# Reordering of the mixer's attention start, conv-gate, out-projection and weight-split schedule, with a matching move of one adaLN column in the first phase

A Trainium2 kernel in raw Bass, reviewed for correctness before it was run.

## The reference

~~~python
import jax, jax.numpy as jnp
from jax import lax
import numpy as np
D_MODEL = 1024
BATCH = 1
SEQ = 1024
DEPTH = 1
CHUNK = 64
LEFT_CHUNKS = 8
BAND = (LEFT_CHUNKS + 1) * CHUNK
D_MIX = D_MODEL
D_ATTN = D_MIX // 2
D_CONV = D_MIX - D_ATTN
HEAD_DIM = 64
N_HEADS = D_ATTN // HEAD_DIM
CONV_GROUPS = 8
CONV_WIDTH = 3
MAX_REL = 128
N_REL = 2 * MAX_REL + 1
D_FF = 2816
N_SUB = 3
FFN_RES = 0.5
EPS = 1e-6
NEG_INF = -1e30
kernel_name = "hybrid_chunked_attn_shortconv_macaron_adaln"
def rms_norm(x, g):
    xf = x.astype(jnp.float32)
    y = xf * lax.rsqrt(jnp.mean(xf * xf, axis=-1, keepdims=True) + EPS)
    return (y * g.astype(jnp.float32)).astype(x.dtype)
def adaln_pre(x, g, shift, scale):
    return rms_norm(x, g) * (1.0 + scale[:, None, :]) + shift[:, None, :]
def swiglu(h, w_gu, w_down):
    gu = h @ w_gu
    g, u = jnp.split(gu, 2, axis=-1)
    return (jax.nn.silu(g) * u) @ w_down
def chunked_rel_attention(q, k, v, rel_bias):
    B, S, H, Dh = q.shape
    nc = S // CHUNK
    pad = LEFT_CHUNKS * CHUNK
    k_pad = jnp.pad(k, ((0, 0), (pad, 0), (0, 0), (0, 0)))
    v_pad = jnp.pad(v, ((0, 0), (pad, 0), (0, 0), (0, 0)))
    q_chunks = q.reshape(B, nc, CHUNK, H, Dh).transpose(1, 0, 2, 3, 4)
    a = jnp.arange(CHUNK)[:, None]
    j = jnp.arange(BAND)[None, :]
    rel_idx = jnp.clip(j - pad - a, -MAX_REL, MAX_REL) + MAX_REL
    bias = rel_bias[:, rel_idx].astype(jnp.float32)
    sm_scale = HEAD_DIM ** -0.5
    def one_chunk(args):
        i, qc = args
        start = i * CHUNK
        kb = lax.dynamic_slice_in_dim(k_pad, start, BAND, axis=1)
        vb = lax.dynamic_slice_in_dim(v_pad, start, BAND, axis=1)
        s = jnp.einsum('bqhd,bkhd->bhqk', qc, kb,
                       preferred_element_type=jnp.float32) * sm_scale + bias
        key_pos = start - pad + jnp.arange(BAND)
        s = jnp.where((key_pos >= 0)[None, None, None, :], s, NEG_INF)
        p = jax.nn.softmax(s, axis=-1)
        return jnp.einsum('bhqk,bkhd->bqhd', p.astype(vb.dtype), vb)
    out = lax.map(one_chunk, (jnp.arange(nc), q_chunks))
    return out.transpose(1, 0, 2, 3, 4).reshape(B, S, H, Dh)
def causal_depthwise_conv(u, w_conv, b_conv):
    ch = u.shape[-1]
    y = lax.conv_general_dilated(
        u, w_conv[:, None, :].astype(u.dtype), window_strides=(1,),
        padding=[(CONV_WIDTH - 1, 0)], dimension_numbers=('NWC', 'WIO', 'NWC'),
        feature_group_count=ch)
    return y + b_conv
def hybrid_mixer(h, w_in, q_norm_g, k_norm_g, rel_bias, w_conv, b_conv,
                 g_attn_out, g_conv_out, w_out):
    B, S, _ = h.shape
    proj = h @ w_in
    q, k, v, xc, gate_b, gate_c = jnp.split(
        proj, [D_ATTN, 2 * D_ATTN, 3 * D_ATTN, 3 * D_ATTN + D_CONV,
               3 * D_ATTN + 2 * D_CONV], axis=-1)
    q = rms_norm(q.reshape(B, S, N_HEADS, HEAD_DIM), q_norm_g)
    k = rms_norm(k.reshape(B, S, N_HEADS, HEAD_DIM), k_norm_g)
    v = v.reshape(B, S, N_HEADS, HEAD_DIM)
    y_attn = chunked_rel_attention(q, k, v, rel_bias).reshape(B, S, D_ATTN)
    y_conv = gate_b * causal_depthwise_conv(gate_c * xc, w_conv, b_conv)
    y = jnp.concatenate([rms_norm(y_attn, g_attn_out), rms_norm(y_conv, g_conv_out)], axis=-1)
    return y @ w_out
def setup_inputs(seed: int = 0) -> dict:
    key = jax.random.key(seed)
    ks = jax.random.split(key, 24)
    f32 = jnp.float32
    D, L = D_MODEL, DEPTH
    nrm = lambda k, shape, s: jax.random.normal(k, shape, f32) * s
    return {
        "x": nrm(ks[0], (BATCH, SEQ, D), 1.0),
        "c": nrm(ks[1], (BATCH, D), 1.0),
        "w_ada": nrm(ks[2], (L, D, N_SUB * 3 * D), 0.1 * D ** -0.5),
        "b_ada": nrm(ks[3], (L, N_SUB * 3 * D), 0.01),
        "g_norm": 1.0 + nrm(ks[4], (L, N_SUB, D), 0.02),
        "w_ffn1_in": nrm(ks[5], (L, D, 2 * D_FF), D ** -0.5),
        "w_ffn1_out": nrm(ks[6], (L, D_FF, D), D_FF ** -0.5),
        "w_in": nrm(ks[7], (L, D, 3 * D_ATTN + 3 * D_CONV), D ** -0.5),
        "q_norm_g": 1.0 + nrm(ks[8], (L, HEAD_DIM), 0.02),
        "k_norm_g": 1.0 + nrm(ks[9], (L, HEAD_DIM), 0.02),
        "rel_bias": nrm(ks[10], (L, N_HEADS, N_REL), 0.2),
        "w_conv": nrm(ks[11], (L, CONV_WIDTH, D_CONV), CONV_WIDTH ** -0.5),
        "b_conv": nrm(ks[12], (L, D_CONV), 0.01),
        "g_attn_out": 1.0 + nrm(ks[13], (L, D_ATTN), 0.02),
        "g_conv_out": 1.0 + nrm(ks[14], (L, D_CONV), 0.02),
        "w_out": nrm(ks[15], (L, D_MIX, D), D_MIX ** -0.5),
        "w_ffn2_in": nrm(ks[16], (L, D, 2 * D_FF), D ** -0.5),
        "w_ffn2_out": nrm(ks[17], (L, D_FF, D), D_FF ** -0.5),
        "g_final": 1.0 + nrm(ks[18], (L, D), 0.02),
    }
def reference(x, c, w_ada, b_ada, g_norm, w_ffn1_in, w_ffn1_out, w_in, q_norm_g,
              k_norm_g, rel_bias, w_conv, b_conv, g_attn_out, g_conv_out, w_out,
              w_ffn2_in, w_ffn2_out, g_final):
    B = x.shape[0]
    for l in range(DEPTH):
        mod = (jax.nn.silu(c) @ w_ada[l] + b_ada[l]).reshape(B, N_SUB, 3, D_MODEL)
        shift, scale, gate = mod[:, :, 0], mod[:, :, 1], mod[:, :, 2]
        h = adaln_pre(x, g_norm[l, 0], shift[:, 0], scale[:, 0])
        x = x + FFN_RES * (1.0 + gate[:, 0])[:, None, :] * swiglu(h, w_ffn1_in[l], w_ffn1_out[l])
        h = adaln_pre(x, g_norm[l, 1], shift[:, 1], scale[:, 1])
        y = hybrid_mixer(h, w_in[l], q_norm_g[l], k_norm_g[l], rel_bias[l], w_conv[l],
                         b_conv[l], g_attn_out[l], g_conv_out[l], w_out[l])
        x = x + (1.0 + gate[:, 1])[:, None, :] * y
        h = adaln_pre(x, g_norm[l, 2], shift[:, 2], scale[:, 2])
        x = x + FFN_RES * (1.0 + gate[:, 2])[:, None, :] * swiglu(h, w_ffn2_in[l], w_ffn2_out[l])
        x = rms_norm(x, g_final[l])
    return x
_drawn_inputs = setup_inputs
def setup_inputs(seed=0):
    import zlib
    import numpy as np
    out = dict(_drawn_inputs(seed))
    spreads = {}
    factors = {'q_norm_g': 7.396,
     'k_norm_g': 6.485,
     'b_conv': 8.0,
     'g_attn_out': 105.656,
     'g_conv_out': 117.761,
     'g_final': 24.434,
     'rel_bias': 3.398,
     'w_ffn2_in': 4.925,
     'w_ffn2_out': 4.928}
    for name, (base, spread) in spreads.items():
        noise = np.random.default_rng([zlib.crc32(name.encode()), seed]).standard_normal(out[name].shape)
        drawn = base * np.exp(spread * noise) if base else spread * noise
        out[name] = __import__('jax').numpy.asarray(drawn.astype(out[name].dtype))
    for name, factor in factors.items():
        out[name] = (out[name] * factor).astype(out[name].dtype)
    return out
~~~

## The kernel before

This version passed the check below.

Parts that the change does not touch are left out, as marked.

~~~python
from contextlib import ExitStack
import concourse.bass as bass
from concourse import mybir
F32 = mybir.dt.float32
F32R = mybir.dt.float32r
ALU = mybir.AluOpType
ACT = mybir.ActivationFunctionType
P = 128
D = 1024
S = 1024
FF = 2816
HALVES = 2
T = S // HALVES
TT = T // P
KD = D // P
KF = FF // P
DA = D // 2
KA = DA // P
HEADS = 8
HD = 64
CHUNK = 64
LEFT = 8
NBAND = LEFT * CHUNK // P + 1
BANDW = NBAND * P
MAX_REL = 128
EPS = 1e-6
NEG = -1e30
CW = KD * P
RAW = 2
RING = 4
OUT_BLOCKS = (8, 8, 6)
ADA_TILES = 3 * 3 * KD
ADA_FIRST = 20
ADA_GROUP = 4
ADA_SUMS = [(0, 4), (8, 2), (4, 4), (12, 2), (16, 4)]
PHASES = ["ffn", "ffn", "mix", "mix", "ffn", "ffn"]
IN_CHUNKS = {"ffn": 2 * KF, "mix": 24}
OUT_CHUNKS = {"ffn": 3 * KD, "mix": KD}
MIX_V, MIX_QK, MIX_CONV = 0, 4, 12
CHUNK_BASE = [sum(IN_CHUNKS[q] + OUT_CHUNKS[q] for q in PHASES[:p]) for p in range(len(PHASES))]
N_CHUNKS = sum(IN_CHUNKS[q] + OUT_CHUNKS[q] for q in PHASES)
NORM_TILES = [KD, KD, KD, KD, KA, KD, KA, KD, KD, KD]
NORM_OF_PHASE_OUT = [2, 3, 5, 7, 8, 9]
NORM_IN_PHASE = [1, 2, 3, 5, 7, 8]
NORM_CONV = {2: 4, 3: 6}
SM_C, SM_BADA, SM_GN, SM_GF, SM_QG, SM_KG, SM_WC, SM_BC, SM_GC = 0, 8, 80, 104, 112, 113, 114, 126, 130
SM_COLS = 134
# ... lines 48 to 51 left out
def build(nc, xT, w_ada, small, w_f1i, w_f1o, w_mix, w_mo, w_f2i, w_f2o, bias_ext, g_attn, out):
# ... lines 53 to 57 left out
    KB = 1024
    x = at("x", HALVES * KD * T, F32, 0)
    R_H = 32 * KB
    h_hi = at("h_hi", KD * T, F32R, R_H)
    h_lo = at("h_lo", KD * T, F32R, R_H + 16 * KB)
    R_HID = 64 * KB
    hid_hi = at("hid_hi", KF * T, F32R, R_HID)
    hid_lo = at("hid_lo", KF * T, F32R, R_HID + 44 * KB)
    R_W = 152 * KB
# ... lines 67 to 69 left out
    R_T = 192 * KB
# ... lines 71 to 77 left out
    R_S = R_T + 14 * KB
# ... lines 79 to 105 left out
    START = 3
# ... lines 107 to 114 left out
    UW = T + 2
# ... lines 116 to 130 left out
    with ctx:
        pair = [ctx.enter_context(nc.psum_tensor(f"pair{i}", [P, 1024], F32)) for i in range(4)]
        bank = [pair[i // 2][:, (i % 2) * 512:(i % 2 + 1) * 512] for i in range(8)]
        tpair = pair[2]
        STAT, ADAB = 6, 7
        GATE_B = (4, 5, 6, 7)
        def y_bank(qt):
            return bank[7 - qt % 2]
        def sem(name):
            return ctx.enter_context(nc.semaphore(name))
# ... lines 141 to 210 left out
        CREDIT = 4
        block = ctx.enter_context(nc.Block())
        def wc(tap, ct):
            return sm[:, SM_WC + tap * KA + ct:SM_WC + tap * KA + ct + 1]
        def ph(p):
            return CHUNK_BASE[p], IN_CHUNKS[PHASES[p]], PHASES[p]
        J_BASE = {0: 0, 1: KF, 4: 2 * KF, 5: 3 * KF}
        ADA_IN_BASE = {0: ADA_FIRST, 1: ADA_FIRST + KF + KD}
        ADA_OUT_BASE = {0: ADA_FIRST + KF}
        MIX_NO = {2: 0, 3: 1}
        UNITS = TT * HEADS
        CONV_STATS, CONV_SPREAD, CONV_SPLIT = 4, 7, 8
        def spair(s):
            return pair[s % 2]
        def mod_col(sub, part, k):
            return (3 * sub + part) * KD + k
        @block.sync
        def _(sp):
            sp.dma_start(sm[:], small).then_inc(small_in, 16)
            def ada_load(g):
                src = w_ada[bass.ds(g * ADA_GROUP, ADA_GROUP)].rearrange("a p c -> p a c")
                dst = col(ada0, g * ADA_GROUP * CW, ADA_GROUP * CW).rearrange("p (a c) -> p a c", a=ADA_GROUP)
                sp.dma_start(dst, src).then_inc(ada0_in[g], 16)
            def load(n, src, cols, slot):
                if not (isinstance(n, int) and n < RAW):
                    sp.wait_ge(w_ready, n - RAW + 1)
                sp.dma_start(col(raw, slot * CW, cols), src).then_inc(raw_in[slot], 16)
            def chunk_src(w, i):
                return w[bass.ds(i, 1)].rearrange("a p c -> (a p) c")
            HX = KD * T // 2
# ... lines 241 to 392 left out
        def _(act):
# ... lines 394 to 476 left out
            for p in range(len(PHASES)):
# ... lines 478 to 487 left out
                else:
# ... lines 489 to 499 left out
                    def qk_spread(u):
                        g = 8 * mx + u
                        act.wait_ge(qbc_done, g + 1)
                        act.wait_ge(qk_done, g) if g else None
                        nc.scalar.copy(sq[:], bank[5][:]).then_inc(qr_done, 1)
                    for u in range(8):
                        qk_square(u)
# ... lines 507 to 511 left out
                    for c in range(12):
                        if c < 4:
                            act.wait_ge(w_used, b + MIX_CONV + c + 1)
                            nc.scalar.copy(col(cg, c * T, T), bank[c][:]).then_inc(cg_done, 1)
                            if c < 2:
                                qk_spread(6 + c)
                        if c < 8:
                            split_hi(b + RING + MIX_CONV, 0, c)
                    def conv_square(ct):
                        act.wait_ge(yc_done, KA * mx + ct + 1)
                        square(col(yc, ct * T, T), NORM_CONV[p], ct)
                    def conv_part(ct):
                        act.wait_ge(y_tmp, KA * mx + ct + 1)
                        nc.scalar.copy(col(y_hi, (KA + ct) * T, T), tmp[:]).then_inc(y_hi_done, 1)
                    def softmax(s):
                        qt, h = s // HEADS, s % HEADS
# ... lines 528 to 540 left out
                        nc.scalar.activation(sq[:], ytok[:], ACT.Square, accum_out=ssum[:]).then_inc(ysq_done, 1)
                    def y_split(qt):
                        n = TT * mx + qt
                        act.wait_ge(yT_mm, n + 1)
                        yb = y_bank(qt)
                        src = bass.AP(yb[:].tensor, yb[:].offset + P - 1, [list(yb[:].ap[0]), [P, KA], [-1, P]])
                        dst = y_hi[:, 0:KA * T].rearrange("p (t c) -> p t c", t=KA)[:, :, qt * P:(qt + 1) * P]
                        nc.scalar.copy(dst, src).then_inc(ya_hi_done, 1)
                    for s in range(UNITS):
                        if s < KA:
                            conv_square(s)
                        softmax(s)
                        if s < 4:
                            split_hi(b + RING + MIX_CONV, 0, 8 + s)
                        if s == CONV_SPREAD:
                            spread(NORM_CONV[p], col(rstd, (p % 2) * T, T))
                        if 0 <= s - CONV_SPLIT < KA:
                            conv_part(s - CONV_SPLIT)
                        if s % HEADS == 4 and s > HEADS:
                            y_square(s // HEADS - 1)
                        if s % HEADS == 7 and s > HEADS:
                            y_split(s // HEADS - 1)
                    y_square(TT - 1)
# ... lines 564 to 577 left out
        def _(dve):
# ... lines 579 to 582 left out
            nc.vector.memset(acc[:], 0.0).then_inc(acc_done, 1)
            def split_lo(nb, k, c):
                n = nb + c
                slot = n % RING
                dve.wait_ge(w_hi_done, n + 1 + k)
                nc.vector.tensor_tensor(col(w_lo, slot * CW, CW), col(raw, (n % RAW) * CW, CW),
                                        col(w_hi, slot * CW, CW).bitcast(F32), ALU.subtract).then_inc(w_ready, 1)
            def add_square(n, t):
                dve.wait_ge(sq_done, norm_sq(n) + t + 1)
                dve.wait_ge(acc_done, norm_acc(n) + t + 1)
                nc.vector.tensor_tensor(acc[:], acc[:], sq[:], ALU.add).then_inc(acc_done, 1)
            def mean(n):
# ... lines 595 to 600 left out
                nc.vector.tensor_scalar(var[:, 0:TT], bank[STAT][:, 0:TT], 1.0 / width, EPS,
                                        ALU.mult, ALU.add).then_inc(var_done, 1)
                if n < 9:
                    nc.vector.memset(acc[:], 0.0).then_inc(acc_done, 1)
            def h_first(ne, m, sub, hf):
# ... lines 606 to 608 left out
                nc.vector.scalar_tensor_tensor(tmp[:], col(x, (hf * KD + m) * T, T),
                                               a_scale[:, bass.ds(sub * KD + m, 1)], col(rstd, hf * T, T),
                                               ALU.mult, ALU.mult).then_inc(h_tmp, 1)
            def h_second(ne, m, sub):
                dve.wait_ge(h_hi_done, KD * ne + m + 1)
# ... lines 614 to 617 left out
            def link(ins):
                chain[0] += 1
                ins.then_inc(mod_chain, 1)
                dve.wait_ge(mod_chain, chain[0])
            def modulation(sub, parts, k0=0, k1=KD):
                lo, hi = sub * KD + k0, sub * KD + k1
# ... lines 624 to 638 left out
            dve.wait_ge(sc_done, 1)
            nc.vector.tensor_scalar(qg[:], sm[:, SM_QG:SM_QG + 1], HD ** -0.5, None, ALU.mult)
            def ada_first(n, k0, k1):
                f, tiles = ADA_SUMS[n]
                if k0 == 0:
                    dve.wait_ge(ada0_in[f // ADA_GROUP], 16)
                    if n == 2:
                        dve.wait_ge(ada_mm, 8)
                    if n == 4:
                        dve.wait_ge(ada_mm, 18)
                w4 = col(ada0, f * CW, tiles * CW).rearrange("p (a k c) -> p a k c", a=tiles, k=KD)
                dst = {1: col(ada_acc2, 0, 2 * P), 3: col(ada_acc2, 2 * P, 2 * P)}.get(n, ada_acc[:])
                a3 = dst.rearrange("p (a c) -> p a c", a=tiles)
                for k in range(k0, k1):
                    if k == 0:
                        nc.vector.tensor_scalar(a3, w4[:, :, 0, :], s_c[:, 0:1], None, ALU.mult).then_inc(ada_chain, 1)
                    else:
                        dve.wait_ge(ada_chain, KD * n + k)
                        nc.vector.scalar_tensor_tensor(a3, w4[:, :, k, :], s_c[:, k:k + 1], a3,
                                                       ALU.mult, ALU.add).then_inc(ada_chain, 1)
            def add_first(hf, t):
                dve.wait_ge(sq_done, norm_sq(hf) + t + 1)
                dve.wait_ge(acc_done, norm_acc(hf) + t + 1)
                nc.vector.tensor_tensor(acc[:], acc[:], col(start_ring, (t % START) * T, T), ALU.add).then_inc(acc_done, 1)
            def h_some(m0, m1):
                for m in range(m0, m1 + 1):
                    slot = col(start_ring, (m % START) * T, T)
                    if m < m1:
                        if m >= START:
                            dve.wait_ge(h_ready, m - START + 1)
                        nc.vector.scalar_tensor_tensor(slot, col(x, m * T, T), a_scale[:, m:m + 1], col(rstd, 0, T),
                                                       ALU.mult, ALU.mult).then_inc(h_tmp, 1)
                    if m > m0:
                        slot = col(start_ring, ((m - 1) % START) * T, T)
# ... lines 673 to 682 left out
            split_lo(0, 0, 0)
            split_lo(0, 0, 1)
            dve.wait_ge(ada_mm, 8)
            modulation(0, (0, 1), 0, KD // 2)
            dve.wait_ge(rstd_done, 1)
            h_some(0, KD // 2)
            ada_first(2, 0, KD)
            ada_first(3, 0, KD)
            split_lo(0, 0, 2)
            dve.wait_ge(ada_mm, 18)
            modulation(0, (0, 1), KD // 2, KD)
            split_lo(0, 0, 3)
            h_some(KD // 2, KD)
            for t in range(KD):
                add_first(1, t)
            def ffn_in(p, i, jj):
                b, j0 = CHUNK_BASE[p], J_BASE[p]
                jl = j0 + jj
                split_lo(b + RING, 4 * i, 2 * jj)
                dve.wait_ge(gate_done, CREDIT + jl + 1 + 2 * i)
                dve.wait_ge(w_used, b + 2 * jj + 2 + 4 * i)
                dve.wait_ge(hid_done, CREDIT + jl + 2 * i)
                nc.vector.tensor_tensor(tmp[:], sq[:], bank[2 + jj][:], ALU.mult).then_inc(prod_done, 1)
                split_lo(b + RING, 4 * i, 2 * jj + 1)
                dve.wait_ge(hid_hi_done, jl + 1 + 2 * i)
# ... lines 708 to 718 left out
            def final(m, hf, dst):
                nc.vector.scalar_tensor_tensor(col(dst, m * T, T), col(x, (hf * KD + m) * T, T),
                                               sm[:, SM_GF + m:SM_GF + m + 1], col(rstd, hf * T, T),
                                               ALU.mult, ALU.mult).then_inc(out_done, 1)
            def out_tile(p, i, m, last):
                b, nin, kind = ph(p)
# ... lines 725 to 736 left out
                side_second(p, 4 * i + m)
                dve.wait_ge(w_used, n + per + k)
                xt = col(x, (hf * KD + m + 4 * i) * T, T)
                nc.vector.scalar_tensor_tensor(xt, bank[m][:], gate[:, bass.ds(sub * KD + m + 4 * i, 1)], xt,
# ... lines 741 to 744 left out
            for p in range(len(PHASES)):
# ... lines 746 to 748 left out
                if kind == "ffn":
# ... lines 750 to 759 left out
                    if p == 0:
                        dve.wait_ge(ada_rest_mm, ADA_GROUP)
                        dve.wait_ge(ada_mm, ADA_FIRST - ADA_GROUP + KF)
                        modulation(0, (2,))
                        modulation(1, (0, 1))
                    if p == 1:
                        dve.wait_ge(ada_mm, ADA_TILES - ADA_GROUP)
                        modulation(1, (2,))
                        modulation(2, (0, 1, 2))
                    dve.wait_ge(rstd_done, {0: 2, 1: 3, 4: 8, 5: 9}[p])
                else:
                    mx = MIX_NO[p]
# ... lines 772 to 774 left out
                    def qk_mean(u):
# ... lines 776 to 779 left out
                        if u == 0:
                            dve.wait_ge(pow_done, nrm + 1)
                        nc.vector.tensor_scalar(var[:], bank[4][:, 0:8], 1.0 / HD, EPS, ALU.mult, ALU.add)\
                            .then_inc(qvar_done, 1)
                    def qk_scale(u):
                        g, t = 8 * mx + u, u // 2
                        dve.wait_ge(qr_done, g + 1)
                        if u % 2 == 0:
                            dst, gc = col(q_sb, t * T, T), qg[:, 0:1]
                        else:
                            dst, gc = col(k_sb, t * S + mx * T, T), sm[:, SM_KG:SM_KG + 1]
                        nc.vector.scalar_tensor_tensor(dst, bank[u % 4][:], gc, sq[:], ALU.mult, ALU.mult)\
                            .then_inc(qk_done, 1)
                    for u in range(8):
                        split_lo(b + RING + MIX_QK, 0, u)
                        if u >= 1:
                            qk_mean(u - 1)
                        if u >= 2:
                            qk_scale(u - 2)
                    for c in range(12):
                        ct = c % 4
                        if c < 2:
                            if c == 0:
                                qk_mean(7)
                            qk_scale(6 + c)
                        if c < 8:
                            split_lo(b + RING + MIX_CONV, 0, c)
                        ug = col(u_sb, ct * UW, UW)
                        cgt = col(cg, ct * T, T)
                        cv = 4 * (KA * mx + ct)
                        if 4 <= c < 8:
                            if mx == 0:
                                nc.vector.memset(ug[:, 0:2], 0.0).then_inc(halo_done, 1)
                            else:
                                nc.vector.tensor_copy(ug[:, 0:2], halo[:, 2 * ct:2 * ct + 2]).then_inc(halo_done, 1)
                            dve.wait_ge(cg_done, KA * mx + ct + 1)
                            dve.wait_ge(w_used, b + MIX_CONV + c + 1)
                            nc.vector.tensor_tensor(ug[:, 2:UW], bank[ct][:], cgt, ALU.mult).then_inc(cv_chain, 1)
                            dve.wait_ge(halo_done, 2 * KA * mx + ct + 1)
                            dve.wait_ge(cv_chain, cv + 1)
                            nc.vector.tensor_scalar(cgt, ug[:, 2:UW], wc(2, ct), sm[:, SM_BC + ct:SM_BC + ct + 1],
                                                    ALU.mult, ALU.add).then_inc(cv_chain, 1)
                            for tap in (1, 0):
                                dve.wait_ge(cv_chain, cv + 3 - tap)
                                nc.vector.scalar_tensor_tensor(cgt, ug[:, tap:tap + T], wc(tap, ct), cgt,
                                                               ALU.mult, ALU.add).then_inc(cv_chain, 1)
                        if c >= 8:
                            dve.wait_ge(w_used, b + MIX_CONV + c + 1)
                            dve.wait_ge(cv_chain, cv + 4)
                            nc.vector.tensor_tensor(col(yc, ct * T, T), bank[GATE_B[ct]][:], cgt, ALU.mult)\
                                .then_inc(yc_done, 1)
                            if mx == 0:
                                nc.vector.tensor_copy(halo[:, 2 * ct:2 * ct + 2], ug[:, T:UW]).then_inc(halo_done, 1)
                    def conv_first(ct):
                        g = KA * mx + ct
                        dve.wait_ge(rstd_done, NORM_CONV[p] + 1) if ct == 0 else None
                        dve.wait_ge(yc_ready, g) if g else None
                        nc.vector.scalar_tensor_tensor(tmp[:], col(yc, ct * T, T), sm[:, SM_GC + ct:SM_GC + ct + 1],
                                                       col(rstd, (p % 2) * T, T), ALU.mult, ALU.mult).then_inc(y_tmp, 1)
                    def conv_second(ct):
                        dve.wait_ge(y_hi_done, KA * mx + ct + 1)
                        yl = (KA + ct) * T
                        nc.vector.tensor_tensor(col(y_lo, yl, T), tmp[:], col(y_hi, yl, T).bitcast(F32),
                                                ALU.subtract).then_inc(yc_ready, 1)
                    def scores(s):
                        qt, h = s // HEADS, s % HEADS
                        nb = min(NBAND, TT * mx + qt + 1)
                        g = UNITS * mx + s
                        dve.wait_ge(s_mm, g + 1)
                        if g >= 2:
                            dve.wait_ge(t_mm, g - 1)
                        if qt == 0:
                            dve.wait_ge(bias_ok, 2 * (HEADS * mx + h + 1))
                        off = (s % 2) * BANDW
                        nc.vector.tensor_tensor_reduce(
                            out=s_sb[:, off:off + nb * P], in0=spair(s)[:, 0:nb * P],
                            in1=bias[:, (h + 1) * BANDW - nb * P:(h + 1) * BANDW],
                            scale=-1.0, scalar=3e38, op0=ALU.add, op1=ALU.min,
                            accum_out=nmax[:, s % 2:s % 2 + 1]).then_inc(s_done, 1)
                    def probs(s):
                        qt = s // HEADS
                        nb = min(NBAND, TT * mx + qt + 1)
                        g = UNITS * mx + s
# ... lines 863 to 867 left out
                    def y_rows(qt):
                        n = TT * mx + qt
                        dve.wait_ge(pv_mm, UNITS * mx + HEADS * (qt + 1))
                        r = (qt % 2) * HEADS
                        if n:
# ... lines 873 to 878 left out
                        nc.vector.tensor_tensor(ytok[:].rearrange("p (h d) -> p h d", h=HEADS),
                                                y_bank(qt)[:].rearrange("p (h d) -> p h d", h=HEADS), rb,
                                                ALU.mult).then_inc(yt_done, 1)
                    def y_norm(qt):
                        n = TT * mx + qt
                        dve.wait_ge(ysq_done, n + 1)
                        if n:
                            dve.wait_ge(ypow_done, n)
                        nc.vector.tensor_scalar(yvar[:], ssum[:], 1.0 / DA, EPS, ALU.mult, ALU.add).then_inc(yvar_done, 1)
                    def y_norm2(qt):
                        n = TT * mx + qt
# ... lines 890 to 896 left out
                        yb = y_bank(qt)
                        src = bass.AP(yb[:].tensor, yb[:].offset + P - 1, [list(yb[:].ap[0]), [P, KA], [-1, P]])
                        sl = slice(qt * P, (qt + 1) * P)
                        hi = y_hi[:, 0:KA * T].rearrange("p (t c) -> p t c", t=KA)[:, :, sl]
                        lo = y_lo[:, 0:KA * T].rearrange("p (t c) -> p t c", t=KA)[:, :, sl]
                        nc.vector.tensor_tensor(lo, src, hi.bitcast(F32), ALU.subtract).then_inc(ya_ready, 1)
                    for s in range(UNITS + 3):
                        if s < UNITS:
                            scores(s)
                        if 2 <= s < UNITS + 2:
                            probs(s - 2)
                        if s < KA:
                            add_square(NORM_CONV[p], s)
                        if s < 4:
                            split_lo(b + RING + MIX_CONV, 0, 8 + s)
                        if s == CONV_STATS:
                            mean(NORM_CONV[p])
                        if 0 <= s - CONV_SPLIT - 1 < KA:
                            conv_second(s - CONV_SPLIT - 1)
                        if 0 <= s - CONV_SPLIT < KA:
                            conv_first(s - CONV_SPLIT)
                        if s > HEADS:
                            qt = s // HEADS - 1
                            if s % HEADS == 3:
# ... lines 921 to 943 left out
            mean(9)
            dve.wait_ge(rstd_done, 10)
            for m in range(KD):
                final(m, 1, out_sb1)
        @block.tensor
        def _(pe):
            def passes(dst, lh, ll, rh, rl, first, last):
                nc.tensor.matmul(dst, lh, rh, start=first, stop=False)
                nc.tensor.matmul(dst, lh, rl, start=False, stop=False)
                return nc.tensor.matmul(dst, ll, rh, start=False, stop=last)
            def w_block(slot, k):
                c = slot * CW + k * P
                return w_hi[:, c:c + P], w_lo[:, c:c + P]
# ... lines 957 to 982 left out
            def ada_direct(f0):
                pe.wait_ge(ada0_in[f0 // ADA_GROUP], 16)
                for f in range(f0, f0 + 2):
                    for k in range(KD):
                        mm = nc.tensor.matmul(bank[ADAB][:, f:f + 1], ada0[:, f * CW + k * P:f * CW + (k + 1) * P],
                                              s_c[:, k:k + 1], start=(k == 0), stop=(k == KD - 1))
                    mm.then_inc(ada_mm, 1)
            def hidden_ada(p, i, jj):
                if p in ADA_IN_BASE:
                    f = ADA_IN_BASE[p] + jj + 2 * i
                    pe.wait_ge(ada_ready, f - ADA_FIRST + 1)
                    ada_column(f, ada_w, 0).then_inc(ada_mm, 1)
            pe.wait_ge(const_done, 6)
            pe.wait_ge(sc_done, 1)
# ... lines 997 to 1001 left out
            def first_tiles(jj, k0, k1):
                for k in range(k0, k1):
                    pe.wait_ge(h_ready, k + 1)
                    for part in range(2):
                        c = 2 * jj + part
                        pe.wait_ge(w_ready, c + 1)
                        mm = passes(bank[2 * part + jj][:], *w_block(c, k), *act_tile(h_hi, h_lo, k), k == 0, k == KD - 1)
                        if k == KD - 1:
                            mm.then_inc(w_used, 1)
            first_tiles(0, 0, KD // 2)
            pe.wait_ge(mod_chain, 3)
            hidden_ada(0, 0, 0)
            ada_direct(14)
            ada_summed(2, ada_mm)
            ada_summed(3, ada_mm)
            hidden_ada(0, 0, 1)
            first_tiles(1, 0, KD // 2)
            first_tiles(0, KD // 2, KD)
            first_tiles(1, KD // 2, KD)
            def ffn_in(p, i, jj):
                b, j0 = CHUNK_BASE[p], J_BASE[p]
                for part in range(2):
                    c = 2 * jj + part
                    pe.wait_ge(w_ready, b + c + 1 + 4 * i)
                    pe.wait_ge(gate_done if part == 0 else prod_done, CREDIT - 1 + j0 + jj + 2 * i)
                    if part == 1 and jj == 1:
                        pe.wait_ge(x_done, CREDIT + KD * p)
                    dst = bank[2 * part + jj]
                    for k in range(KD):
                        mm = passes(dst[:], *w_block(c, k), *act_tile(h_hi, h_lo, k), k == 0, k == KD - 1)
                    mm.then_inc(w_used, 1)
                hidden_ada(p, i, jj)
            for p in range(len(PHASES)):
                b, nin, kind = ph(p)
                nrm = NORM_IN_PHASE[p]
                if p and kind == "ffn" and PHASES[p - 1] == "ffn":
                    pe.wait_ge(h_ready, KD * (p + 1))
                    pe.wait_ge(x_done, CREDIT + KD * p - 1)
                if kind == "ffn":
                    if p == 0:
                        pe.wait_ge(mod_chain, 6)
                        for jj in range(2):
                            ffn_in(p, 1, jj)
                        ada_summed(4, ada_rest_mm)
                    if p == 4:
                        for k0 in (0, KD // 2):
                            for part in range(2):
                                pe.wait_ge(w_ready, b + part + 1)
                                pe.wait_ge(x_done, CREDIT + KD * p - 3 + 2 * part)
                                for k in range(k0, k0 + KD // 2):
                                    pe.wait_ge(h_ready, KD * p + k + 1)
                                    mm = passes(bank[2 * part][:], *w_block(part, k), *act_tile(h_hi, h_lo, k),
                                                k == 0, k == KD - 1)
                                if k == KD - 1:
                                    mm.then_inc(w_used, 1)
                        ffn_in(p, 0, 1)
                    with pe.Fori({0: 2, 4: 1}.get(p, 0), KF // 2 - 1) as i:
# ... lines 1059 to 1065 left out
                    def out_col(p, i, m):
                        n = b + nin + 3 * m
                        k = 0
                        for c, nb in enumerate(OUT_BLOCKS):
                            pe.wait_ge(w_ready, n + c + 1 + 12 * i)
                            pe.wait_ge(hid_done, CREDIT + J_BASE[p] + (16 if c < 2 else KF))
                            if c == 0:
                                pe.wait_ge(x_done, CREDIT + KD * p + m - 3 + 4 * i)
                            for e in range(nb):
                                mm = passes(bank[m][:], *w_block((3 * m + c) % RING, e), *act_tile(hid_hi, hid_lo, k),
                                            k == 0, k == KF - 1)
                                k += 1
                            mm.then_inc(w_used, 1)
                        if p in ADA_OUT_BASE:
                            f = ADA_OUT_BASE[p] + m + 4 * i
                            pe.wait_ge(mod_chain, 11)
                            pe.wait_ge(ada_ready, f - ADA_FIRST + 1)
                            ada_column(f, ada_w, 0).then_inc(ada_mm, 1)
                    with pe.Fori(0, 2) as i:
                        for m in range(4):
                            out_col(p, i, m)
                else:
# ... lines 1088 to 1099 left out
                    def projection(n, bk):
                        pe.wait_ge(w_ready, n + 1)
                        for k in range(KD):
                            mm = passes(bank[bk][:], *w_block(n % RING, k), *act_tile(h_hi, h_lo, k), k == 0, k == KD - 1)
                        mm.then_inc(w_used, 1)
                    def qk_stats(u):
                        g = 8 * mx + u
                        pe.wait_ge(qsq_done, g + 1)
                        pe.wait_ge(qvar_done, g) if g else None
                        pe.wait_ge(v_done, TT * (mx + 1)) if u == 0 else None
                        for t in range(TT):
# ... lines 1111 to 1113 left out
                    def qk_spread(u):
                        g = 8 * mx + u
                        pe.wait_ge(qrow_done, g + 1)
                        pe.wait_ge(qr_done, g) if g else None
                        for t in range(TT):
                            mm = nc.tensor.transpose(bank[5][:, t * P:(t + 1) * P], qrow[:, t * P:(t + 1) * P], ident[:])
# ... lines 1120 to 1136 left out
                            pe.wait_ge(qk_done, 8 * mx + 5 + c)
                        else:
                            pe.wait_ge(cg_done, KA * mx + c - 3)
                        projection(b + MIX_CONV + c, c % 4)
                        if c == 0:
                            qk_stats(7)
                            qk_spread(6)
                        if c == 1:
                            qk_spread(7)
                    pe.wait_ge(qvar_done, 8 * (mx + 1))
                    pe.wait_ge(qr_done, 8 * (mx + 1))
                    pe.wait_ge(rstd_done, nrm + 1)
                    for k in range(KD):
                        for ct in range(KA):
                            n = b + MIX_CONV + 8 + ct
                            pe.wait_ge(w_ready, n + 1)
                            mm = passes(bank[GATE_B[ct]][:], *w_block(n % RING, k), *act_tile(h_hi, h_lo, k),
                                        k == 0, k == KD - 1)
                            if k == KD - 1:
                                mm.then_inc(w_used, 1)
                        if k < KD - 1:
                            mm.then_inc(h_free, 1)
                    def score_mm(s):
                        qt, h = s // HEADS, s % HEADS
                        g = UNITS * mx + s
                        qg_ = TT * mx + qt
                        nb = min(NBAND, qg_ + 1)
                        r0 = (h % 2) * HD
                        if h == 0:
                            pe.wait_ge(qrev_done, qg_ + 1)
                        if s >= 2:
                            pe.wait_ge(s_done, g - 1)
                        elif s == 0:
                            pe.wait_ge(cv_chain, 4 * (KA * mx + KA - 1) + 1)
                        lhs = q_rev[qt % 2][r0:r0 + HD, (h // 2) * P:(h // 2 + 1) * P]
                        c0 = (h // 2) * S + (qg_ + 1 - nb) * P
# ... lines 1173 to 1176 left out
                        mm.then_inc(s_mm, 1)
                    def prob_mm(s):
                        qt = s // HEADS
                        g = UNITS * mx + s
                        nb = min(NBAND, TT * mx + qt + 1)
                        pe.wait_ge(p_done, g + 1)
                        pe.wait_ge(pt_done, g) if g else None
                        pe.wait_ge(yc_done, KA * (mx + 1)) if s == 0 else None
                        for a in range(nb):
                            off = (s % 2) * BANDW + a * P
                            mm = nc.tensor.transpose(tpair[:, a * P:(a + 1) * P], s_sb[:, off:off + P], ident[:])
                        mm.then_inc(t_mm, 1)
                    def value_mm(s):
                        qt, h = s // HEADS, s % HEADS
                        qg_ = TT * mx + qt
# ... lines 1192 to 1196 left out
                        if h == 0 and qt == 1:
                            pe.wait_ge(rstd_done, NORM_CONV[p] + 1)
                        for a in range(nb):
                            off = (s % 2) * BANDW + a * P
                            kt = qg_ + 1 - nb + a
                            mm = nc.tensor.matmul(y_bank(qt)[:, h * HD:(h + 1) * HD], pT[:, off:off + P],
                                                  v_sb[:, kt * DA + h * HD:kt * DA + (h + 1) * HD],
                                                  start=(a == 0), stop=(a == nb - 1))
                        mm.then_inc(pv_mm, 1)
                    def y_turn(qt):
                        n = TT * mx + qt
                        pe.wait_ge(yn_done, n + 1)
                        for t in range(KA):
                            mm = nc.tensor.transpose(y_bank(qt)[:, t * P:(t + 1) * P], ytok[:, t * P:(t + 1) * P], ident[:])
                        mm.then_inc(yT_mm, 1)
                    for s in range(UNITS + 3):
                        if s < UNITS:
                            score_mm(s)
                        if 2 <= s < UNITS + 2:
                            prob_mm(s - 2)
                        if s >= 3:
                            value_mm(s - 3)
                        if s == CONV_STATS:
                            norm_stats(NORM_CONV[p])
                        if s == CONV_SPREAD:
                            norm_spread(NORM_CONV[p])
                        if s % HEADS == 6 and HEADS < s < UNITS:
                            y_turn(s // HEADS - 1)
                    def out_part(i, m, part):
                        pe.wait_ge(w_ready, b + nin + m + 1 + 4 * i)
                        pe.wait_ge(x_done, CREDIT + KD * p + m - 3 + 4 * i)
                        pe.wait_ge(yc_ready, KA * (mx + 1)) if part == 0 else pe.wait_ge(ya_ready, TT * (mx + 1))
                        for e in range(KA):
                            k = (KA, 0)[part] + e
                            mm = passes(bank[m][:], *w_block(m, k), *act_tile(y_hi, y_lo, k),
                                        part == 0 and e == 0, part == 1 and e == KA - 1)
                        if part == 1:
                            mm.then_inc(w_used, 1)
                    for m in range(2):
                        out_part(0, m, 0)
                    y_turn(TT - 1)
                    out_part(0, 2, 0)
                    for m in range(3):
                        out_part(0, m, 1)
                    for part in range(2):
                        out_part(0, 3, part)
                    for m in range(4):
                        for part in range(2):
                            out_part(1, m, part)
            norm_stats(9)
            norm_spread(9)
def kernel(**inputs):
    import numpy as np
    import concourse.bacc as bacc
    from concourse import mybir as mb
# ... lines 1252 to 1280 left out
    for name, a in arrays.items():
        feed[name] = np.ascontiguousarray(a)
        args.append(nc.dram_tensor(name, a.shape, mb.dt.from_np(a.dtype), kind="ExternalInput").ap())
    args.append(nc.dram_tensor("out", (HALVES * KD, P, T), mb.dt.float32, kind="ExternalOutput").ap())
# ... lines 1285 to 1289 left out
~~~

## The change

The change fills stalls on the tensor engine around the start of attention. The first two score tiles are issued in the middle of the conv-gate matmuls, and the DVE reduces them before it multiplies the gates. The conv norm and the output-weight splits move to later steps of the attention loop. In the first mixer half, where a score tile fills only one bank of its pair, two half out-projections run inside the loop. In the first phase one hidden adaLN column moves behind more matmuls, so the DVE can start the second half of the modulation one column earlier.

~~~diff
--- before.py
+++ after.py
@@ -218,9 +218,12 @@
         ADA_IN_BASE = {0: ADA_FIRST, 1: ADA_FIRST + KF + KD}
         ADA_OUT_BASE = {0: ADA_FIRST + KF}
         MIX_NO = {2: 0, 3: 1}
         UNITS = TT * HEADS
-        CONV_STATS, CONV_SPREAD, CONV_SPLIT = 4, 7, 8
+        CONV_SQUARE, CONV_STATS, CONV_SPREAD, CONV_SPLIT = 2, 6, 8, 9
+        OUT_SPLITS = [(4, 5, 6, 7), (16, 18, 24, 26)]
+        H_EARLY = 5
+        OUT_EARLY = 2 * HEADS
         def spair(s):
             return pair[s % 2]
         def mod_col(sub, part, k):
             return (3 * sub + part) * KD + k
@@ -546,13 +549,13 @@
                         src = bass.AP(yb[:].tensor, yb[:].offset + P - 1, [list(yb[:].ap[0]), [P, KA], [-1, P]])
                         dst = y_hi[:, 0:KA * T].rearrange("p (t c) -> p t c", t=KA)[:, :, qt * P:(qt + 1) * P]
                         nc.scalar.copy(dst, src).then_inc(ya_hi_done, 1)
                     for s in range(UNITS):
-                        if s < KA:
-                            conv_square(s)
                         softmax(s)
-                        if s < 4:
-                            split_hi(b + RING + MIX_CONV, 0, 8 + s)
+                        if 0 <= s - CONV_SQUARE < KA:
+                            conv_square(s - CONV_SQUARE)
+                        if s in OUT_SPLITS[mx]:
+                            split_hi(b + RING + MIX_CONV, 0, 8 + OUT_SPLITS[mx].index(s))
                         if s == CONV_SPREAD:
                             spread(NORM_CONV[p], col(rstd, (p % 2) * T, T))
                         if 0 <= s - CONV_SPLIT < KA:
                             conv_part(s - CONV_SPLIT)
@@ -644,9 +647,9 @@
                     dve.wait_ge(ada0_in[f // ADA_GROUP], 16)
                     if n == 2:
                         dve.wait_ge(ada_mm, 8)
                     if n == 4:
-                        dve.wait_ge(ada_mm, 18)
+                        dve.wait_ge(ada_mm, 17)
                 w4 = col(ada0, f * CW, tiles * CW).rearrange("p (a k c) -> p a k c", a=tiles, k=KD)
                 dst = {1: col(ada_acc2, 0, 2 * P), 3: col(ada_acc2, 2 * P, 2 * P)}.get(n, ada_acc[:])
                 a3 = dst.rearrange("p (a c) -> p a c", a=tiles)
                 for k in range(k0, k1):
@@ -688,9 +691,9 @@
             h_some(0, KD // 2)
             ada_first(2, 0, KD)
             ada_first(3, 0, KD)
             split_lo(0, 0, 2)
-            dve.wait_ge(ada_mm, 18)
+            dve.wait_ge(ada_mm, 17)
             modulation(0, (0, 1), KD // 2, KD)
             split_lo(0, 0, 3)
             h_some(KD // 2, KD)
             for t in range(KD):
@@ -795,20 +798,19 @@
                         if u >= 1:
                             qk_mean(u - 1)
                         if u >= 2:
                             qk_scale(u - 2)
-                    for c in range(12):
+                    for c in range(8):
                         ct = c % 4
                         if c < 2:
                             if c == 0:
                                 qk_mean(7)
                             qk_scale(6 + c)
-                        if c < 8:
-                            split_lo(b + RING + MIX_CONV, 0, c)
+                        split_lo(b + RING + MIX_CONV, 0, c)
                         ug = col(u_sb, ct * UW, UW)
                         cgt = col(cg, ct * T, T)
                         cv = 4 * (KA * mx + ct)
-                        if 4 <= c < 8:
+                        if c >= 4:
                             if mx == 0:
                                 nc.vector.memset(ug[:, 0:2], 0.0).then_inc(halo_done, 1)
                             else:
                                 nc.vector.tensor_copy(ug[:, 0:2], halo[:, 2 * ct:2 * ct + 2]).then_inc(halo_done, 1)
@@ -822,15 +824,16 @@
                             for tap in (1, 0):
                                 dve.wait_ge(cv_chain, cv + 3 - tap)
                                 nc.vector.scalar_tensor_tensor(cgt, ug[:, tap:tap + T], wc(tap, ct), cgt,
                                                                ALU.mult, ALU.add).then_inc(cv_chain, 1)
-                        if c >= 8:
-                            dve.wait_ge(w_used, b + MIX_CONV + c + 1)
-                            dve.wait_ge(cv_chain, cv + 4)
-                            nc.vector.tensor_tensor(col(yc, ct * T, T), bank[GATE_B[ct]][:], cgt, ALU.mult)\
-                                .then_inc(yc_done, 1)
-                            if mx == 0:
-                                nc.vector.tensor_copy(halo[:, 2 * ct:2 * ct + 2], ug[:, T:UW]).then_inc(halo_done, 1)
+                    def conv_gate(ct):
+                        dve.wait_ge(w_used, b + MIX_CONV + 8 + ct + 1)
+                        dve.wait_ge(cv_chain, 4 * (KA * mx + ct) + 4)
+                        nc.vector.tensor_tensor(col(yc, ct * T, T), bank[GATE_B[ct]][:], col(cg, ct * T, T), ALU.mult)\
+                            .then_inc(yc_done, 1)
+                        if mx == 0:
+                            nc.vector.tensor_copy(halo[:, 2 * ct:2 * ct + 2], u_sb[:, ct * UW + T:(ct + 1) * UW])\
+                                .then_inc(halo_done, 1)
                     def conv_first(ct):
                         g = KA * mx + ct
                         dve.wait_ge(rstd_done, NORM_CONV[p] + 1) if ct == 0 else None
                         dve.wait_ge(yc_ready, g) if g else None
@@ -849,8 +852,10 @@
                         if g >= 2:
                             dve.wait_ge(t_mm, g - 1)
                         if qt == 0:
                             dve.wait_ge(bias_ok, 2 * (HEADS * mx + h + 1))
+                        if s == 0:
+                            dve.wait_ge(h_free, (KD - 1) * mx + H_EARLY)
                         off = (s % 2) * BANDW
                         nc.vector.tensor_tensor_reduce(
                             out=s_sb[:, off:off + nb * P], in0=spair(s)[:, 0:nb * P],
                             in1=bias[:, (h + 1) * BANDW - nb * P:(h + 1) * BANDW],
@@ -902,14 +907,17 @@
                         nc.vector.tensor_tensor(lo, src, hi.bitcast(F32), ALU.subtract).then_inc(ya_ready, 1)
                     for s in range(UNITS + 3):
                         if s < UNITS:
                             scores(s)
+                        if s == 1:
+                            for ct in range(KA):
+                                conv_gate(ct)
                         if 2 <= s < UNITS + 2:
                             probs(s - 2)
-                        if s < KA:
-                            add_square(NORM_CONV[p], s)
-                        if s < 4:
-                            split_lo(b + RING + MIX_CONV, 0, 8 + s)
+                        if 0 <= s - CONV_SQUARE < KA:
+                            add_square(NORM_CONV[p], s - CONV_SQUARE)
+                        if s in OUT_SPLITS[mx]:
+                            split_lo(b + RING + MIX_CONV, 0, 8 + OUT_SPLITS[mx].index(s))
                         if s == CONV_STATS:
                             mean(NORM_CONV[p])
                         if 0 <= s - CONV_SPLIT - 1 < KA:
                             conv_second(s - CONV_SPLIT - 1)
@@ -1013,11 +1021,12 @@
             hidden_ada(0, 0, 0)
             ada_direct(14)
             ada_summed(2, ada_mm)
             ada_summed(3, ada_mm)
-            hidden_ada(0, 0, 1)
             first_tiles(1, 0, KD // 2)
             first_tiles(0, KD // 2, KD)
+            pe.wait_ge(mod_chain, 6)
+            hidden_ada(0, 0, 1)
             first_tiles(1, KD // 2, KD)
             def ffn_in(p, i, jj):
                 b, j0 = CHUNK_BASE[p], J_BASE[p]
                 for part in range(2):
@@ -1038,9 +1047,8 @@
                     pe.wait_ge(h_ready, KD * (p + 1))
                     pe.wait_ge(x_done, CREDIT + KD * p - 1)
                 if kind == "ffn":
                     if p == 0:
-                        pe.wait_ge(mod_chain, 6)
                         for jj in range(2):
                             ffn_in(p, 1, jj)
                         ada_summed(4, ada_rest_mm)
                     if p == 4:
@@ -1142,21 +1150,8 @@
                             qk_stats(7)
                             qk_spread(6)
                         if c == 1:
                             qk_spread(7)
-                    pe.wait_ge(qvar_done, 8 * (mx + 1))
-                    pe.wait_ge(qr_done, 8 * (mx + 1))
-                    pe.wait_ge(rstd_done, nrm + 1)
-                    for k in range(KD):
-                        for ct in range(KA):
-                            n = b + MIX_CONV + 8 + ct
-                            pe.wait_ge(w_ready, n + 1)
-                            mm = passes(bank[GATE_B[ct]][:], *w_block(n % RING, k), *act_tile(h_hi, h_lo, k),
-                                        k == 0, k == KD - 1)
-                            if k == KD - 1:
-                                mm.then_inc(w_used, 1)
-                        if k < KD - 1:
-                            mm.then_inc(h_free, 1)
                     def score_mm(s):
                         qt, h = s // HEADS, s % HEADS
                         g = UNITS * mx + s
                         qg_ = TT * mx + qt
@@ -1208,21 +1203,24 @@
                         pe.wait_ge(yn_done, n + 1)
                         for t in range(KA):
                             mm = nc.tensor.transpose(y_bank(qt)[:, t * P:(t + 1) * P], ytok[:, t * P:(t + 1) * P], ident[:])
                         mm.then_inc(yT_mm, 1)
-                    for s in range(UNITS + 3):
-                        if s < UNITS:
-                            score_mm(s)
-                        if 2 <= s < UNITS + 2:
-                            prob_mm(s - 2)
-                        if s >= 3:
-                            value_mm(s - 3)
-                        if s == CONV_STATS:
-                            norm_stats(NORM_CONV[p])
-                        if s == CONV_SPREAD:
-                            norm_spread(NORM_CONV[p])
-                        if s % HEADS == 6 and HEADS < s < UNITS:
-                            y_turn(s // HEADS - 1)
+                    pe.wait_ge(qvar_done, 8 * (mx + 1))
+                    pe.wait_ge(qr_done, 8 * (mx + 1))
+                    pe.wait_ge(rstd_done, nrm + 1)
+                    for k in range(KD):
+                        if k == H_EARLY:
+                            score_mm(0)
+                            score_mm(1)
+                        for ct in range(KA):
+                            n = b + MIX_CONV + 8 + ct
+                            pe.wait_ge(w_ready, n + 1)
+                            mm = passes(bank[GATE_B[ct]][:], *w_block(n % RING, k), *act_tile(h_hi, h_lo, k),
+                                        k == 0, k == KD - 1)
+                            if k == KD - 1:
+                                mm.then_inc(w_used, 1)
+                        if k < KD - 1:
+                            mm.then_inc(h_free, 1)
                     def out_part(i, m, part):
                         pe.wait_ge(w_ready, b + nin + m + 1 + 4 * i)
                         pe.wait_ge(x_done, CREDIT + KD * p + m - 3 + 4 * i)
                         pe.wait_ge(yc_ready, KA * (mx + 1)) if part == 0 else pe.wait_ge(ya_ready, TT * (mx + 1))
@@ -1231,16 +1229,34 @@
                             mm = passes(bank[m][:], *w_block(m, k), *act_tile(y_hi, y_lo, k),
                                         part == 0 and e == 0, part == 1 and e == KA - 1)
                         if part == 1:
                             mm.then_inc(w_used, 1)
-                    for m in range(2):
-                        out_part(0, m, 0)
+                    for s in range(2, UNITS + 3):
+                        if s < UNITS:
+                            score_mm(s)
+                        if 2 <= s < UNITS + 2:
+                            prob_mm(s - 2)
+                        if s >= 3:
+                            value_mm(s - 3)
+                        if mx == 0 and s == OUT_EARLY:
+                            out_part(0, 1, 0)
+                            out_part(0, 3, 0)
+                        if s == CONV_STATS:
+                            norm_stats(NORM_CONV[p])
+                        if s == CONV_SPREAD:
+                            norm_spread(NORM_CONV[p])
+                        if s % HEADS == 6 and HEADS < s < UNITS:
+                            y_turn(s // HEADS - 1)
+                    out_part(0, 0, 0)
+                    out_part(0, 2 if mx == 0 else 1, 0)
                     y_turn(TT - 1)
-                    out_part(0, 2, 0)
+                    if mx == 1:
+                        out_part(0, 2, 0)
                     for m in range(3):
                         out_part(0, m, 1)
-                    for part in range(2):
-                        out_part(0, 3, part)
+                    if mx == 1:
+                        out_part(0, 3, 0)
+                    out_part(0, 3, 1)
                     for m in range(4):
                         for part in range(2):
                             out_part(1, m, part)
             norm_stats(9)
~~~

## The check

The check is the build for the chip, then a run in the instruction-level simulator with its race detector on. The run must end, and the outputs must be finite and agree with the reference within bounds. The ways it can end:

A. it passes
B. a data race: two accesses to the same memory (SBUF, PSUM or DRAM) that nothing orders, a PSUM bank conflict among them
C. a semaphore race: a wait that different increments can meet, or an increment or clear that is not ordered with a wait and can change what the wait sees
D. deadlock or hang: instructions wait on each other for ever, whether the build finds the cycle, the simulator stops, or the run times out
E. NaN or inf turns up in an output or on the way
F. wrong values: finite, but they differ from the reference by more than the check allows
G. a read of memory that was never written or still holds another tile's data, or an access out of bounds
H. the build refuses the kernel: no space, an operand or instruction that the hardware rules do not allow, or a check of the builder such as low-precision accumulation
I. the chip stops the program with an error

## The review, before the run

**Early scores, PE side.** At `k == H_EARLY` the PE runs `score_mm(0)` and `score_mm(1)` into pairs 0 and 1 (banks 0–3). The gate groups stay open in banks 4–7, so no zero region is shared. Banks 0–3 were last read by the DVE's `ug` products. `score_mm(0)` waits for `cv_chain` at 4·(4·mx+3)+1, the `ug` product of ct=3, so all four banks have been read. That wait also follows `qk_scale(7)` in DVE order.

**Early scores, DVE side.** `s_sb` apparently shares memory with the h tiles. `scores(0)` waits for `h_free` at 7·mx+5, reached after k=0..4. Each half adds 7, so the thresholds 5 and 12 are right. ACT's softmax follows through `s_done`. pT is first written by `probs(0)`, after `conv_gate` has waited for all four gate chunks.

**Cycle check.** The gate matmuls need `w_ready` up to b+24. `split_lo(b+16+c)` for c=0..7 supplies it before `scores(0)`. PE k=5..7 needs nothing from `scores`. `conv_gate` at s==1 waits only for `w_used` and for `cv_chain`, which the DVE itself has raised earlier. `score_mm(2)` needs `s_done` 1. `prob_mm(0)` needs `yc_done` 4·(mx+1), which the DVE reaches before `scores(2)` waits for `t_mm`. No cycle.

**Gate banks.** tpair is banks 4–5 and y_bank is 7/6. `prob_mm(0)` waits for `yc_done` first, and value matmuls and `norm_stats` follow in PE order. `value_mm(8)` into bank 6 still waits for `rstd_done`.

**Halo.** `u_sb[:, ct*UW+T:(ct+1)*UW]` is the same two columns. `halo_done` reaches 4, then 8, in the same order, so the mx=1 threshold 8+ct+1 holds.

**Conv norm.** Squares and adds run at s=2..5, mean and stats at 6, spread at 8. `conv_first` runs at 9..12 and `conv_second` at 10..13. ACT's `conv_part(3)` and `y_square(0)` both fall at s=12. The DVE issues `conv_first(3)` before its y-stage work there, so they cannot block each other.

**Output weight splits.** ACT and DVE use the same `OUT_SPLITS[mx]`. Each list has four entries, so chunks b+24..b+27 stay in order. `split_lo` at step s needs `split_hi` after `softmax(s)`, which needs the earlier `scores(s)`.

**Early out parts.** For mx=0, nb is at most 4: 512 fp32 columns, exactly bank 0 or 2. Banks 1 and 3 are free for `out_part(0,1,0)` and `out_part(0,3,0)` at s=16. No later score clears their written bits. `yc_ready` 4 comes at DVE s=13 and `w_ready` b+28 at s=7. The part-1 calls keep order 0,1,2,3, so the `w_used` counts hold. Each m gets each part once in both halves. Bank 2 is safe before `y_turn(3)`, provided the elided wait in `value_mm(31)` is the expected one on `probs(31)`, which follows `scores(31)`. For mx=1, where nb is 5, the old order is kept.

**adaLN counts.** 8 columns, then one hidden (9), two direct (11), four summed (15), two summed (17). Columns 4–7 and 12–15 are complete at 17, and `ada_acc` was last read at 15. Bank 7 is not written again until the PE has waited for `mod_chain` 6, the second half's three links. `hidden_ada(0, 0, 1)` is still the 18th increment. `first_tiles(0, KD // 2, KD)` already needs that modulation, so the added wait costs nothing and closes no loop in the shown code.

**Shapes and numerics.** Operand shapes, dtypes and arithmetic are unchanged.

**Least trusted.** The elided producer of `qrev_done`. If it waited for the whole h area, or stood behind masks for late bias heads, `score_mm(0)` at k=5 would hang. A bias load queued behind a delayed output-weight load would hang too. The q that is reversed is complete after `qk_scale(6)`, and bias is needed at s=0, so early placement of both is the natural reading. A wrong extent for `s_sb` would be a race, but the value 5 looks chosen for that extent.

Chances: A 84%, B 5%, C 1%, D 6%, E 0.5%, F 2%, G 1%, H 0.4%, I 0.1%.

Forecast: A.

## The result

The version passed the check.

## Which parts matter

Each of these was run through the same check:

- the change without its part at lines 648 to 799 (from `dve.wait_ge(ada_mm, 18)`) of the kernel before: deadlocked ("DeadlockException: Deadlock detected! / simulate(): machine quiescent with 18 timeline(s) still parked — deadlock: /   core 0 I-11911: parked on SemWait { wait: SyncWait { sync_type: semaphore, id: 112, ant_name: Some("w_ready"), wait_mode: sem_ge_reg, wait_value: None, wait_reg: Some("SP_tmp_126") }, receive_overhead_ns: 0 }")
- the change without its part at lines 826 to 911 (from `if c >= 8:`) of the kernel before: deadlocked ("DeadlockException: Deadlock detected! / simulate(): machine quiescent with 15 timeline(s) still parked — deadlock: /   core 0 I-1249: parked on SemWait { wait: SyncWait { sync_type: semaphore, id: 125, ant_name: Some("var_done"), wait_mode: sem_ge_imm, wait_value: Some(5), wait_reg: None }, receive_overhead_ns: 8 }")
- the change without its part at lines 1146 to 1242 (from `pe.wait_ge(qvar_done, 8 * (mx + 1))`) of the kernel before: passed the check

## Why

The version passes because each move keeps the waits that guarded the old order, and the one count that shifts, 18 to 17, is changed in the DVE's waits to match the new PE order. Some producers sit in lines left out, so part of this rests on matching counts.

**The adaLN column in the first phase.** After the 8 columns of the first half, the PE adds one hidden column (9), `ada_direct(14)` (11), four summed columns (15) and two more (17). These complete columns 4–7 and 12–15, which `modulation(0, (0, 1), KD // 2, KD)` needs, so `dve.wait_ge(ada_mm, 17)` is enough. `hidden_ada(0, 0, 1)` stays the 18th increment. It now comes after `pe.wait_ge(mod_chain, 6)`, so the PE does not write bank 7 while that modulation may still read it.

The new PE order needs the new DVE count, and a run agrees. Without the part at lines 648 to 799, the DVE waits for 18 ahead of that modulation and of `h_some(KD // 2, KD)`. On the PE, the 18th increment stands behind `first_tiles(0, KD // 2, KD)`, which needs `h_ready` 5, and behind `mod_chain` 6. Both come from DVE code after its wait. That ring is enough for the deadlock seen. The printed `w_ready` wait is one parked timeline, plausibly downstream. The part also restores `range(12)` in the mixer, but in code that follows this wait.

**Gates between `scores(1)` and `scores(2)`.** On the DVE, `conv_gate` at s==1 comes before `scores(2)`, whose `dve.wait_ge(t_mm, g - 1)` needs `t_mm` 1 in the first half and 33 in the second. On the PE, `prob_mm(0)` raises that after waiting for `yc_done` 4·(mx+1), which the gates have already supplied. With the gates after `scores(2)`, the two would wait on each other (not run).

Without the part at lines 826 to 911 the run deadlocked. The old gate code under `if c >= 8:` is unreachable in a loop of 8, so `yc_done` never rises and `prob_mm(0)` stays parked. The restored `add_square` also stands at DVE s=0, before `scores(1)`, while ACT's `conv_square(0)` stands after `softmax(2)`. The printed wait for `var_done` 5 fits, since norm 4, the first conv norm, is the fifth mean.

**Early score tiles.** They use banks 0–3, while the open gate groups use 4–7. The wait on `cv_chain` at 4·(4·mx+3)+1 follows the last `ug` product, so the DVE has read all four banks. `h_free` rises 7 times per half, so the DVE's thresholds 5 and 12 mean k=0..4 in each half.

**Early out parts.** With `mx == 0`, nb is at most 4, so scores fill at most 512 columns and banks 1 and 3 are free. At PE s=16 the needed `yc_ready` 4 comes from DVE s=13, and `w_ready` b+28 from DVE s=7. Without the `mx == 0` test, the second half would wait at PE s=16 for `w_ready` b+26. The DVE raises that at s=18, after `scores(18)`, which needs a later PE score tile: a deadlock (not run). The part-1 calls still run m=0,1,2,3, so the `w_used` order holds.

**The conv norm.** PE `value_mm(8)` at loop step 11 waits for `rstd_done` of the conv norm. `CONV_SPREAD` is 8, ahead of it. A value of 11 or more would put `norm_spread` behind that wait (not run).

Without the part at lines 1146 to 1242, the run passed. The new DVE and ACT order therefore also works with the old PE mixer order, and the early PE issue is not needed for correctness.

The runs do not settle whether the `h_free` wait is needed or whether 5 is the smallest safe value, and the layout of `s_sb` is left out. They do not test `mod_chain` 6 alone, and show no speed gain.

## On a chip

The Trainium skill's PSUM page says that two engines on one bank and quadrant at once raise an error on the chip, and that colliding reads mostly return wrong data. By the code shown, the new overlaps keep the engines on different banks. No run on a chip is shown, so the order under real timing and any gain in speed stay open.

## The review in hindsight

The forecast was right. Two steps decided it. The first was the count "8 columns, then one hidden (9), two direct (11), four summed (15), two summed (17)", paired with the remark that `hidden_ada(0, 0, 1)` is still the 18th increment. The run that restored the wait for 18 deadlocked, as that count implies.

The second was the cycle check, which placed `conv_gate` before the `t_mm` wait of `scores(2)` and after `scores(1)`. The run without that DVE part also deadlocked, which agrees, though that run also restored the old place of `add_square`, which would hang by itself.

The review gave its least trust to the producer of `qrev_done`, which is in lines left out. It kept that as a small chance of a hang, and the pass closed it for this run. The remark that the added `mod_chain` wait closes no loop was correct for the new pairing of 17 and 6. No step of the review is contradicted by the runs.

## What to carry to other kernels

When an instruction that raises a semaphore moves behind other work, recount every wait on that semaphore on the other engines. Here the old count of 18 against the new PE order deadlocked. When work moves out of a loop, check that the shortened range and the new call site go together. A loop of 8 with the old `c >= 8` branch never issued the gates, and that run also hung. A parked wait that the tool prints need not be the cause: follow code order back to the first wait whose producer stands behind it.
